# A change to a kernel

A Trainium2 kernel in raw Bass. Each change is traced through the code before it is run; then its result is given, and at the end why.

## The inputs

From the reference program:

~~~python
D_MODEL = 1024
BATCH = 1
SEQ = 256
DEPTH = 1
DEC_BATCH = 8
DEC_SEQ = 1
PAST_LEN = 1024
PAGE_SIZE = 128
POOL_WINDOWS = (2, 4, 8, 16)
N_POOL_GROUPS = len(POOL_WINDOWS)
POOL_GROUP_DIM = D_MODEL // 8
D_POOL = N_POOL_GROUPS * POOL_GROUP_DIM
POOL_STATE_LEN = max(POOL_WINDOWS) - 1
HEAD_DIM = 64
N_HEADS = D_MODEL // 128
D_ATT = N_HEADS * HEAD_DIM
Q_BLOCK = 128
FORGET_BIAS_INIT = 3.0
N_BRANCHES = 2
D_IN = D_POOL + 3 * D_ATT + N_HEADS + N_BRANCHES * D_MODEL
N_EXPERT_GROUPS = 4
EXPERTS_PER_GROUP = 8
N_EXPERTS = N_EXPERT_GROUPS * EXPERTS_PER_GROUP
TOP_K_IN_GROUP = 2
D_EXPERT = D_MODEL // 2
RMS_EPS = 1e-6
kernel_name = 'hybrid_pool_fox_hmoe_step'
~~~

The reference program's inputs, by name, type and shape:

~~~text
x_prompt: float32 [1, 256, 1024]
x_sample: float32 [8, 1, 1024]
cache_k: float32 [1, 80, 128, 8, 64]
cache_v: float32 [1, 80, 128, 8, 64]
cache_logf: float32 [1, 80, 128, 8]
state_pool: float32 [1, 8, 15, 512]
page_table: int32 [8, 8]
norm_mix: float32 [1, 1024]
w_in: float32 [1, 1024, 4104]
b_forget: float32 [1, 8]
w_pool: float32 [1, 4, 128, 128]
pool_scale: float32 [1, 512]
w_up_pool: float32 [1, 512, 1024]
w_up_att: float32 [1, 512, 1024]
w_out: float32 [1, 1024, 1024]
norm_ffn: float32 [1, 1024]
w_router_group: float32 [1, 1024, 4]
b_router_group: float32 [1, 4]
w_router_expert: float32 [1, 4, 1024, 8]
b_router_expert: float32 [1, 4, 8]
w_gate: float32 [1, 32, 1024, 512]
w_up: float32 [1, 32, 1024, 512]
w_down: float32 [1, 32, 512, 1024]
norm_final: float32 [1024]
~~~

## The kernel

This version passes the check below. Parts that the changes do not touch are left out, as marked.

~~~python
import numpy as np
import concourse.bass as bass
from concourse import mybir
from contextlib import ExitStack
F32 = mybir.dt.float32
I32 = mybir.dt.int32
ALU = mybir.AluOpType
ACT = mybir.ActivationFunctionType
AX = mybir.AxisListType
P = 128
D = 1024
DK = D // P
SEQ = 256
PB = SEQ // P
NS = 8
TOK = SEQ + NS
TPAD = SEQ + 32
HEADS, HD = 8, 64
DC = HEADS * HD
CC = DC // P
PAGES, ROWS = 8, 128
NPHYS = 80
WINDOWS = (2, 4, 8, 16)
PLEN = 15
GROUPS, PER_GROUP = 4, 8
EXPERTS = GROUPS * PER_GROUP
# ... lines 27 to 31 left out
C_U, C_Q, C_K, C_V = 0, 1, 2, 3
W_FORGET = 4 * DC
W_GATE = W_FORGET + HEADS
NT = 2 * DK
GPS = DC // P
CAP = 32
RANKS = 288
MAXOVER = 2 * TOK // CAP
# ... lines 40 to 45 stand in the diff
    inside = (t >= s) & (t - s < w)
    own = (s == t).astype(np.float64)
    first = inside / np.minimum(t + 1, w) - own
    full = inside / w - own
    before = ((t + P - s) < w)[:, :PLEN] / w
# ... lines 51 to 57 left out
def constants():
# ... lines 59 to 69 left out
    mask[:, P:] = np.where(t <= s, 0.0, -BIG)
    other = np.zeros((P, NS))
# ... lines 72 to 77 stand in the diff
        "ones": np.ones((P, P)),
# ... lines 79 to 81 left out
        "first": np.tile(np.arange(EXPERTS, 0, -1.0), (P, 1)),
        "expert": np.tile(np.arange(EXPERTS) * 1.0, (P, 1)),
# ... lines 84 to 95 stand in the diff
    for name, a in parts.items():
# ... lines 97 to 99 left out
def build(nc, t):
    early, late, poolc, _ = constants()
    (ce, ne), (cl, nl), (cp, np_) = columns(early), columns(late), columns(poolc)
    ctx = ExitStack()
    with ctx:
        def sb(name, shape, dt=F32):
            return ctx.enter_context(nc.sbuf_tensor(name, shape, dt))
        def sem(name):
            return ctx.enter_context(nc.semaphore(name))
        ring = sb("ring", [P, NSLOT * SLOT + P])
        slot = [ring[:, n * SLOT:(n + 1) * SLOT] for n in range(NSLOT)]
        tok = slot[6].rearrange("p (b c n) -> p b c n", b=PB, c=4)
        qT = slot[7][:, 0:1024].rearrange("p (c n) -> p c n", c=CC)
        kT = slot[7][:, 1024:2048].rearrange("p (c n) -> p c n", c=CC)
        attT = slot[7][:, 2048:2048 + CC * TOK].rearrange("p (c n) -> p c n", c=CC)
# ... lines 115 to 123 left out
        cea = sb("cea", [P, ne])
        cla = sb("cla", [P, nl])
        E = {n: cea[:, a:b] for n, (a, b) in ce.items()}
        L = {n: cla[:, a:b] for n, (a, b) in cl.items()}
        ident = E["ident"]
        nmix = sb("nmix", [P, DK])
        nffn = sb("nffn", [P, DK])
        pay = sb("pay", [P, 12], I32)
        wf = sb("wf", [P, DK, HEADS])
        wre = sb("wre", [P, GROUPS, DK * PER_GROUP])
        wrg = sb("wrg", [P, DK * GROUPS])
        wr = sb("wr", [P, DK, EXPERTS + GROUPS])
        br = sb("br", [EXPERTS + GROUPS, 1])
# ... lines 137 to 142 left out
        hmax, hsum, hinv = stat[:, 0:2], stat[:, 2:4], stat[:, 4:6]
        nmax, rden, dsc = stat[0:NS, 6:7], stat[0:NS, 7:8], stat[:, 8:16]
        rowsq = sb("rowsq", [P, 3, 1])
        root = sb("root", [P, 3, 1])
        rowt = sb("rowt", [P, 3, 1])
# ... lines 148 to 150 left out
        def carve(n, base=None):
            if base is not None:
                at[0] = base
            at[0] += n
            assert at[0] <= NFRONT, at[0]
            return front[:, at[0] - n:at[0]]
# ... lines 157 to 162 left out
        probs = probs_all[:, 0:6 * P].rearrange("p (i n) -> p i n", i=2)
        probsT = probs_all[:, 6 * P:]
# ... lines 165 to 192 left out
        ra = carve(3 * 32).rearrange("p (b n) -> p b n", b=3)
        rb = carve(3 * 32).rearrange("p (b n) -> p b n", b=3)
        em = carve(3 * 32).rearrange("p (b n) -> p b n", b=3)
        e1 = carve(3 * 32).rearrange("p (b n) -> p b n", b=3)
        e2 = carve(3 * 32).rearrange("p (b n) -> p b n", b=3)
# ... lines 198 to 201 left out
        sqend = carve(D)
# ... lines 203 to 212 stand in the diff
        zeroI = sb("zeroI", [P, 1], I32)
        icolg = sb("icolg", [P, 1], I32)
# ... lines 215 to 217 left out
        bank = [ctx.enter_context(nc.psum_tensor(f"bank{i}", [P, 512], F32)) for i in range(8)]
        BIG0, BIG1, PART, SUM, QB, CHAIN, SCORES, TR = range(8)
        filled = [sem(f"bank{i}_filled") for i in range(8)]
        taken = [sem(f"bank{i}_taken") for i in range(8)]
# ... lines 222 to 242 stand in the diff
                PLAN.append((pieces[0][2], pieces.pop(0)[1]))
            PLAN.append(step)
# ... lines 245 to 250 stand in the diff
                b = (BIG0, BIG1)[big[0] % 2]
                big[0] += 1
            turn[label] = (b, fills[b])
            fills[b] += 1
        TPOSE = [(QB, 2, 0), (BIG0, 0, 0), (BIG1, 0, 1), (SCORES, 1, 0), (TR, 1, 1)]
        for i, (b, _, _) in enumerate(TPOSE):
            assign(b, "hT", 0, i)
        for step, a in PLAN:
# ... lines 259 to 267 stand in the diff
                assign(QB, "dq", a)
            elif step in ("dmax", "dshift", "datt"):
# ... lines 270 to 279 left out
            elif step in ("gate", "up", "merge"):
                assign(None, step, a)
            elif step == "head":
# ... lines 283 to 289 stand in the diff
                for i in range(4):
                    assign((BIG0, BIG1, SCORES, TR)[i], "out", i)
            elif step == "norm":
# ... lines 293 to 299 stand in the diff
                             "page_table_in", "page_index_in", "pool_weights_in", "router_in", "norm_final_in", "page_forgets_in"))
        out_tok, out_pool, out_y = sem("prompt_rows_written"), sem("outputs_written_by_pool"), sem("y_written")
        l_dve = sem("dve_link")
        s_sq, l_act, s_h, s_pad = sem("rough_roots_ready"), sem("act_link"), sem("rows_normalised"), sem("pads_set")
# ... lines 304 to 307 left out
        s_kprod = sem("key_products_ready")
# ... lines 309 to 316 stand in the diff
        s_xg, s_xt, s_xgT, s_gu, s_gusb, s_guT, s_sg, s_hE, s_dn, s_ysb, s_yst = (sem(n) for n in (
# ... lines 318 to 327 left out
        BLOCKS = ((2, NS), (0, P), (1, P))
        def count_full(*label):
            b, n = turn[label]
            return filled[b], n + 1
# ... lines 332 to 343 left out
        def load_matrix(eng, e, m, q):
            src = t[("w_gate", "w_up", "w_down")[m]][0, bass.ds(e, 1)]
            if m < 2:
                eng.dma_start(slot[q], src.rearrange("e (p k) f -> p (e k f)", p=P)).then_inc(s_slot[q], 16)
            else:
# ... lines 349 to 358 stand in the diff
        block = ctx.enter_context(nc.Block())
        @block.sync
        def _(sp):
# ... lines 362 to 364 left out
            for n, item in enumerate(STREAM):
# ... lines 366 to 373 left out
                elif kind in "KV":
                    if item == ("K", 0):
                        sp.wait_ge(in_ptab, 16)
                    for j in range(PAGES):
                        page = sp.value_load(ptab[0:1, a * PAGES + j:a * PAGES + j + 1], min_val=0, max_val=NPHYS - 1)
                        sp.dma_start(dst[:, j * DC:(j + 1) * DC],
                                     cache[kind][bass.ds(page, 1)].rearrange("g r n -> (g r) n")).then_inc(done, 16)
# ... lines 381 to 387 stand in the diff
                    sp.wait_ge(*count_full("pv", HEADS - 1))
                    sp.wait_ge(*count_full("pool", CC - 1))
# ... lines 390 to 410 left out
            def later_block(r):
# ... lines 412 to 414 left out
                    load_matrix(sp, e, mat, mat)
# ... lines 416 to 422 stand in the diff
            sp.dma_start(yload[:, 1], y_rows[P:2 * P]).then_inc(s_yl[2], 16)
# ... lines 424 to 433 left out
        def _(pool):
# ... lines 435 to 440 left out
            g.indirect_dma_start(lfp[0:NS * PAGES, :], None, t["cache_logf"][0].rearrange("g r h -> g (r h)"),
                                 bass.IndirectOffsetOnAxis(pidx[:, 0:1], 0), bounds_check=NPHYS - 1).then_inc(in_lfp, 16)
            pool.wait_ge(in_route, 16 * 6)
# ... lines 444 to 450 stand in the diff
                elif step == "proj" and a != C_Q:
# ... lines 452 to 454 left out
                    if a == C_U:
                        g.dma_start(t["new_pool_prompt"][0, 0], tok[P - PLEN:P, 1, C_U, :]).then_inc(out_tok, 16)
                        g.dma_start(t["new_pool_sample"][0, :, PLEN - 1, :], samp[0:NS, C_U, :]).then_inc(out_pool, 16)
                    else:
# ... lines 459 to 471 stand in the diff
            nought = pool.alloc_register("nought")
# ... lines 473 to 495 left out
            def later_block(r):
# ... lines 497 to 503 stand in the diff
            act.dma_start(nmix[:], t["norm_mix"][0].rearrange("(p k) -> p k", p=P)).then_inc(in_nm, 16)
            act.dma_start(pidx[:], t["page_table"].rearrange("b (j o) -> (b j) o", o=1)).then_inc(in_pidx, 16)
# ... lines 506 to 518 stand in the diff
            links = [0]
            def link(ins):
# ... lines 521 to 534 stand in the diff
            act.dma_start(state[0:NS * PLEN, :], t["state_pool"][0].rearrange("b j n -> (b j) n")).then_inc(in_pool, 16)
            act.dma_start(wpool[:], t["w_pool"][0].rearrange("g p n -> p g n")).then_inc(in_pool, 16)
            act.dma_start(pscale[:], t["pool_scale"][0].rearrange("(g p) -> p g", p=P), allow_slow_non_contiguous=True).then_inc(in_pool, 16)
            for step, a in PLAN:
                if step == "proj":
                    src = full("part", a)
# ... lines 541 to 543 left out
                    for b in range(PB):
                        src = full("proj", a, b)
                        s.copy(tok[:, b, a, :], src[:]).then_inc(taken[turn["proj", a, b][0]], 1)
                elif step == "forget":
                    act.wait_ge(s_fz, 1)
                    link(s.activation(f_e, f_z, ACT.Abs))
                    s.activation(f_e, f_e, ACT.Exp, scale=-1.0).then_inc(s_fexp, 1)
                    act.wait_ge(s_fw, 1)
# ... lines 552 to 557 stand in the diff
                    src = full("qk", a)[:].rearrange("p (c n) -> p c n", c=CC)
                    s.activation(out, src, ACT.Copy, scale=QSCALE if a < 2 else 1.0).then_inc(taken[TR], 1)
                elif step == "dq":
                    src = full("dq", a)
# ... lines 562 to 575 left out
                elif step == "pool":
# ... lines 577 to 581 left out
                    if a:
                        src = full("mix", a - 1)
                        if a == 1:
                            act.wait_ge(in_pool, 16 * 4)
                        s.activation(mixedT[:, a - 1], src[:, 0:TOK], ACT.Copy, scale=pscale[:, a - 1:a]).then_inc(taken[turn["mix", a - 1][0]], 1)
                elif step == "gate":
# ... lines 588 to 603 stand in the diff
                        act.wait_ge(filled[SUM], turn["osum", half][1])
                        s.copy(part[:], src[:]).then_inc(taken[turn["opart", half][0]], 1)
# ... lines 606 to 618 left out
                elif step == "route":
# ... lines 620 to 622 left out
# ... lines 623 to 631 stand in the diff
# ... lines 632 to 640 left out
        def _(dve):
            v = nc.vector
            links = [0]
            def link(ins):
                links[0] += 1
                ins.then_inc(l_dve, 1)
                dve.wait_ge(l_dve, links[0])
            def full(*label):
                dve.wait_ge(*count_full(*label))
                return bank[turn[label][0]]
# ... lines 651 to 665 stand in the diff
                for i, (k, b, half) in enumerate(TPOSE):
                    src = full("hT", which, i)
# ... lines 668 to 670 left out
                    else:
# ... lines 672 to 679 stand in the diff
            def run_plan():
                for step, a in PLAN:
                    if step == "proj":
                        v.tensor_copy(samp[0:NS, a, :], full("sum", a)[0:NS, :]).then_inc(taken[SUM], 1)
                    elif step == "forget":
                        dve.wait_ge(in_wf, 32)
                        v.tensor_scalar(f_z, full("forget")[0:HEADS, 0:TOK], bf[:, 0:1], None, ALU.add).then_inc(s_fz, 1)
# ... lines 687 to 701 left out
# ... lines 702 to 707 stand in the diff
                        v.tensor_copy(lft[0:NS, 2], src[0:NS, 32:40]).then_inc(taken[CHAIN], 1)
# ... lines 709 to 743 left out
                        link(v.tensor_reduce(nmax, full("dmax", a)[0:HEADS, 0:P], AX.X, ALU.max, negate=True))
                        v.tensor_scalar(dg, ident8, nmax, None, ALU.mult).then_inc(taken[CHAIN], 1)
                    elif step == "dshift":
                        v.tensor_tensor(sc, sc, full("dshift", a)[:, 0:HEADS].unsqueeze(1).to_broadcast([P, PAGES + 1, HEADS]), ALU.add).then_inc(taken[CHAIN], 1)
# ... lines 748 to 751 left out
                    elif step == "dsum":
# ... lines 753 to 755 left out
                        v.scalar_tensor_tensor(mk[0:NS].rearrange("p (h d) -> p h d", h=HEADS),
                                               full("dsum", a)[0:NS, :].rearrange("p (h d) -> p h d", h=HEADS), rden,
                                               ident8.unsqueeze(2).to_broadcast([NS, HEADS, HD]), ALU.mult, ALU.mult).then_inc(taken[SUM], 1)
# ... lines 759 to 782 stand in the diff
                    elif step == "merge":
                        dve.wait_ge(*count_taken("gate", DK + a))
                        dve.wait_ge(*count_taken("up", a))
                        v.scalar_tensor_tensor(gates[:, DK + a], gates[:, DK + a], 1.0, full("merge", a)[:, 0:TOK], ALU.add, ALU.mult).then_inc(taken[turn["merge", a][0]], 1)
# ... lines 787 to 795 left out
                    elif step == "norm":
                        for i, (b, n) in enumerate(BLOCKS):
# ... lines 798 to 803 stand in the diff
                            dve.wait_ge(*count_full("opart", half))
# ... lines 805 to 815 left out
            def route():
# ... lines 817 to 819 left out
                v.tensor_scalar(lgT[0:36, 0:TOK], full("logits")[0:36, 0:TOK], br[:, 0:1], None, ALU.add).then_inc(taken[PART], 1)
                v.tensor_copy(lg, full("logitsT")[:, 0:3 * 36].rearrange("p (b n) -> p b n", b=3)).then_inc(taken[SUM], 1)
# ... lines 822 to 830 left out
                first_of_equals(e2, em, r_m2, EXPERTS, ra)
# ... lines 832 to 844 stand in the diff
                link(v.tensor_tensor_scan(cs, ones8, over, 0.0, ALU.mult, ALU.add))
# ... lines 846 to 848 left out
                link(v.tensor_copy(blkI[0:1, 1:1 + MAXOVER], full("blocks")[0:1, 0:MAXOVER]))
# ... lines 850 to 854 left out
                link(v.tensor_scalar(r_ts, tex, 1.0, None, ALU.add))
# ... lines 856 to 864 stand in the diff
# ... lines 865 to 878 left out
                v.tensor_scalar(oidx[:], otab[:], 4.0, L["group"], ALU.mult, ALU.add).then_inc(s_oidx, 1)
# ... lines 880 to 884 left out
            for i, (b, n) in enumerate(BLOCKS):
                dve.wait_ge(s_yl[i], 16)
                link(v.scalar_tensor_tensor(x[0:n, b], yload[0:n, b, 0], wts[0:n, 0, b:b + 1], x[0:n, b], ALU.mult, ALU.add))
                v.scalar_tensor_tensor(x[0:n, b], yload[0:n, b, 1], wts[0:n, 1, b:b + 1], x[0:n, b], ALU.mult, ALU.add).then_inc(s_x3, 1)
# ... lines 889 to 895 stand in the diff
            m = nc.tensor
            def free(*label):
                b, n = turn[label]
                if n:
                    pe.wait_ge(taken[b], n)
                return bank[b]
# ... lines 902 to 917 left out
            for step, a in PLAN:
# ... lines 919 to 934 left out
                elif step == "forget":
                    out = free("forget")
                    pe.wait_ge(in_wf, 32)
# ... lines 938 to 943 stand in the diff
# ... lines 944 to 946 left out
                elif step == "pages":
                    out = free("pagesT")
                    pe.wait_ge(in_lfp, 16)
                    rows = lfp[0:NS * PAGES].rearrange("p (r h) -> p h r", h=HEADS)
# ... lines 951 to 956 stand in the diff
                    m.matmul(out[:], L["later"], lfT, start=True, stop=False)
# ... lines 958 to 1016 left out
                elif step == "gate":
# ... lines 1018 to 1020 left out
                    for k in range(DK):
# ... lines 1022 to 1027 stand in the diff
                            for i in range(4):
# ... lines 1029 to 1031 left out
                        for b, cols in ((0, slice(0, P)), (1, slice(P, 3 * P))):
                            n = (b + 1) * P
# ... lines 1034 to 1052 stand in the diff
                    if a == 0 and step == "up":
# ... lines 1054 to 1057 left out
                    src = mixedT if step == "up" else attT
# ... lines 1059 to 1082 left out
                elif step == "route":
# ... lines 1084 to 1097 left out
                    for b in range(3):
                        for c in range(b + 1):
                            m.matmul(out[:, 32 * b:32 * b + 32], L["earlier"] if c == b else ones, rr[:, c], start=c == 0, stop=c == b)
# ... lines 1101 to 1106 stand in the diff
            def expert(e, q, in_slots):
# ... lines 1108 to 1162 left out
~~~

## The check

Each version is built for the chip and then run in the instruction-level simulator with its race detector on. The run must end, and the outputs must be finite and agree with the reference within bounds. A version can fail by a data race, a semaphore race, a deadlock, NaN or inf, wrong values, a read of memory that it has not written, or a refusal by the build. The simulator fills memory that was never written with NaN and refuses most reads of bytes that still belong to an earlier tile.

## Change 1, to the kernel above

~~~diff
--- before.py
+++ after.py
@@ -40,6 +40,7 @@
 NONE = 65536
 SLOT = 4096
 NSLOT = 9
+PACE = 13
 FRONT = 6
 def band(w):
     s, t = np.arange(P)[:, None], np.arange(P)[None, :]
@@ -72,6 +73,8 @@
     other[:NS] = np.where(np.eye(NS) > 0, 0.0, -BIG)
     valid = np.ones((P, 3))
     valid[NS:, 2] = 0
+    token = (np.arange(3)[None, :, None] * P + p[:, None, None]) + np.zeros((1, 1, 2))
+    pay = np.stack([token, 2 * token + np.arange(2)[None, None, :]], -1)
     late = {
         "later": (s > t),
         "earlier": (s < t),
@@ -84,12 +87,13 @@
         "block": np.tile(np.arange(1, 9) * float(CAP), (P, 1)),
         "group": (p // 32)[:, None] * 1.0,
         "part": p[:, None] * 1.0,
+        "slots": np.tile(np.arange(CAP) * 1.0, (P, 1)),
+        "group4": (p // 32)[:, None] + 4.0 * NONE,
+        "pay": np.where((token < TOK)[..., None], pay - 1.0 * NONE, 0.0).reshape(P, 12),
     }
     bands = [band(w) for w in WINDOWS]
     pool = {name: np.concatenate([b[i] for b in bands], 1)
             for i, name in enumerate(("first", "full", "before", "state", "mine"))}
-    token = (np.arange(3)[None, :, None] * P + p[:, None, None]) + np.zeros((1, 1, 2))
-    pay = np.stack([token, 2 * token + np.arange(2)[None, None, :]], -1)
     return early, late, pool, pay.reshape(P, 12).astype(np.int32)
 def columns(parts):
     at, out = 0, {}
@@ -203,10 +207,12 @@
         r_gm, r_m1, r_m2, r_top, r_gs, r_ts, tex = (carve(3).unsqueeze(2) for _ in range(7))
         r_oh, r_t4, gex = (carve(3 * GROUPS).rearrange("p (b n) -> p b n", b=3) for _ in range(3))
         slotpos = carve(6).rearrange("p (b c) -> p b c", b=3)
+        rank = carve(6).rearrange("p (b c) -> p b c", b=3)
+        selE = carve(3 * 2 * 2 * EXPERTS).rearrange("p (b c i e) -> p b c i e", b=3, c=2, i=2)
+        selS = carve(3 * 2 * CAP).rearrange("p (b c s) -> p b c s", b=3, c=2)
         lst = carve(1)
         wts = sb("wts", [P, 2, 3])
         posI = sb("posI", [P, 3, 2], I32)
-        tabI = sb("tabI", [P, EXPERTS, 2], I32)
         gidx = sb("gidx", [P, 2, EXPERTS], I32)
         otab = sb("otab", [P, 2], I32)
         oidx = sb("oidx", [P, 2], I32)
@@ -222,21 +228,21 @@
         hs = nc.dram_tensor("h_scratch", [TOK * 4, 256], F32).ap()
         ys = nc.dram_tensor("y_scratch", [TOK * 2 * 4, 256], F32).ap()
         table = nc.dram_tensor("slot_table", [RANKS * EXPERTS, 2], I32).ap()
-        STREAM = [("w", C_Q), ("w", C_K), ("w", C_V), ("K", 0), ("V", 0), ("w", C_U), ("K", 1), ("V", 1), ("g", 0),
-                  ("K", 2), ("V", 2), ("g", 1), ("K", 3), ("V", 3), ("g", 2), ("K", 4), ("V", 4), ("g", 3),
-                  ("K", 5), ("V", 5), ("K", 6), ("V", 6), ("up", 0), ("K", 7), ("V", 7), ("up", 1), ("out", 0), ("out", 1)]
-        where = {item: n % FRONT for n, item in enumerate(STREAM)}
-        loaded, slot_count = {}, [0] * NSLOT
-        for item in STREAM:
-            slot_count[where[item]] += 16 * (PAGES if item[0] in "KV" else 1)
-            loaded[item] = slot_count[where[item]]
-        SLOT_BASE = list(slot_count)
-        PLAN = [("proj", C_Q), ("proj", C_K), ("forget", 0), ("proj", C_V), ("pages", 0)] + [("qk", i) for i in range(4)]
-        fill = ([("proj", C_U)] + [("pool", g) for g in range(CC + 1)] + [("gate", n) for n in range(NT)]
-                + [("head", n) for n in range(HEADS + 1)] + [("up", n) for n in range(DK)])
-        length = {"proj": 16, "pool": 1.5, "gate": 3.7, "head": 3, "up": 2}
-        pieces = sorted((2 + 13 * b + d, b, name) for b in range(NS) for name, d in
-                        (("dq", 0), ("dmax", 9), ("dshift", 11), ("dpv", 14), ("dsum", 18), ("datt", 20)))
+        PLAN = [("proj", C_Q), ("proj", C_K), ("forget", 0), ("proj", C_V), ("forgetT", 0), ("pages", 0), ("dq", 0)]
+        PLAN += [("qk", i) for i in range(4)] + [("bias", 0)]
+        fill = [("proj", C_U)]
+        rest = [("pool", g) for g in range(CC + 1)]
+        for n in range(NT):
+            rest.append(("gate", n))
+            if n % 2:
+                rest.append(("head", n // 2))
+            elif n >= 4:
+                rest.append(("pv", n // 2 - 2))
+        rest += [("up", 0), ("pv", HEADS - 2), ("head", HEADS), ("up", 1), ("up", 2), ("pv", HEADS - 1)] + [("up", n) for n in range(3, DK)]
+        fill += rest
+        length = {"proj": 17, "pool": 2.2, "gate": 3.6, "head": 2.2, "pv": 1, "up": 1.8}
+        pieces = sorted((PACE * b + d, b, name) for b in range(NS) for name, d in
+                        (("dq", 0), ("dmax", 9), ("dshift", 11), ("dpv", 14), ("dsum", 18), ("datt", 21)) if (name, b) != ("dq", 0))
         now = 0
         for step in fill:
             while pieces and pieces[0][0] <= now:
@@ -245,6 +251,24 @@
             now += length[step[0]]
         PLAN += [(name, b) for _, b, name in pieces]
         PLAN += [("merge", n) for n in range(DK)] + [("out", 0), ("norm", 0), ("route", 0)]
+        uses = {("w", c): (("proj", c), ("proj", c)) for c in range(4)}
+        uses.update({("g", n): (("gate", GPS * n), ("gate", GPS * n + GPS - 1)) for n in range(4)})
+        for b in range(NS):
+            uses["K", b] = ("dq", b), ("dq", b)
+            uses["V", b] = ("dpv", b), ("dpv", b)
+        uses["up", 0] = ("up", 0), ("up", DK - 1)
+        uses["up", 1] = ("merge", 0), ("merge", DK - 1)
+        uses["out", 0] = uses["out", 1] = ("out", 0), ("out", 0)
+        STREAM = sorted(uses, key=lambda item: PLAN.index(uses[item][0]))
+        where = {item: n % FRONT for n, item in enumerate(STREAM)}
+        loaded, slot_count = {}, [0] * NSLOT
+        for item in STREAM:
+            slot_count[where[item]] += 16 * (PAGES if item[0] in "KV" else 1)
+            loaded[item] = slot_count[where[item]]
+        SLOT_BASE = list(slot_count)
+        last_step = [max(PLAN.index(uses[i][1]) for i in STREAM if where[i] == q) for q in range(FRONT)]
+        last_step += [PLAN.index(("pv", HEADS - 1)), PLAN.index(("merge", DK - 1)), len(PLAN)]
+        FREED = sorted(range(NSLOT), key=lambda q: last_step[q])
         turn, fills, big = {}, [0] * 8, [0]
         def assign(b, *label):
             if b is None:
@@ -259,9 +283,13 @@
             if step == "proj":
                 assign(PART, "part", a), assign(SUM, "sum", a), assign(None, "proj", a, 0), assign(None, "proj", a, 1)
             elif step == "forget":
-                assign(CHAIN, "forget"), assign(CHAIN, "forgetT")
+                assign(CHAIN, "forget")
+            elif step == "forgetT":
+                assign(CHAIN, "forgetT")
             elif step == "pages":
-                assign(SCORES, "pagesT"), assign(SCORES, "bias")
+                assign(SCORES, "pagesT")
+            elif step == "bias":
+                assign(SCORES, "bias")
             elif step == "qk":
                 assign(TR, "qk", a)
             elif step == "dq":
@@ -283,7 +311,9 @@
                 if a < HEADS:
                     assign(SCORES, "scores", a)
                 if a:
-                    assign(TR, "pT", a - 1), assign(TR, "pv", a - 1)
+                    assign(TR, "pT", a - 1)
+            elif step == "pv":
+                assign(TR, "pv", a)
             elif step == "out":
                 for half in range(2):
                     assign((PART, QB)[half], "opart", half), assign(SUM, "osum", half)
@@ -293,7 +323,7 @@
                 for i, (b, _, _) in enumerate(TPOSE):
                     assign(b, "hT", 1, i)
             elif step == "route":
-                assign(PART, "logits"), assign(SUM, "logitsT"), assign(BIG0, "ranks"), assign(CHAIN, "blocks")
+                assign(PART, "logits"), assign(SUM, "logitsT"), assign(BIG0, "ranks"), assign(BIG1, "slots"), assign(CHAIN, "blocks")
         s_slot = [sem(f"slot{i}_loaded") for i in range(NSLOT)]
         in_xs, in_xp, in_ce, in_cl, in_nm, in_wf, in_ptab, in_pidx, in_pool, in_route, in_nf, in_lfp = (
             sem(n) for n in ("x_sample_in", "x_prompt_in", "early_consts_in", "late_consts_in", "norm_mix_in", "forget_weights_in",
@@ -309,8 +339,8 @@
         s_rmax, s_exp, s_probs, s_merge = sem("row_max_ready"), sem("prompt_exp_ready"), sem("probs_ready"), sem("branches_merged")
         s_hs, s_gsh, s_gex, s_tsh, s_tex = (sem(n) for n in (
             "h2_written", "group_logits_shifted", "group_exp_ready", "top_logits_shifted", "top_exp_ready"))
-        s_rr, s_pos, s_scat, s_tab, s_idx, s_none, s_clear = (sem(n) for n in (
-            "routed_ready", "positions_ready", "table_written", "table_read", "indices_ready", "sentinel_made", "table_cleared"))
+        s_rr, s_sel, s_pos, s_scat, s_idx, s_none, s_clear = (sem(n) for n in (
+            "routed_ready", "slot_factors_ready", "positions_ready", "table_written", "indices_ready", "sentinel_made", "table_cleared"))
         s_wr = sem("router_ready")
         s_otab, s_oidx = sem("later_table_read"), sem("later_indices_ready")
         s_lst, s_icg, s_icy = sem("blocks_listed"), sem("gather_index_ready"), sem("scatter_index_ready")
@@ -349,10 +379,11 @@
                 eng.dma_start(slot[q].rearrange("p (j n) -> p j n", j=FC), src.rearrange("e (j p) n -> p (e j) n", p=P)).then_inc(s_slot[q], 16)
         AFTER = [SLOT_BASE[m] + 16 * len(range(0, EXPERTS, 3)) for m in range(3)]
         by_block = table.rearrange("(j s e) c -> j s e c", s=CAP, e=EXPERTS)
-        def later_blocks(eng, step):
+        def later_blocks(eng, step, before=lambda: None):
             eng.wait_ge(*count_taken("blocks"))
             count = eng.value_load(blkI[0:1, 0:1], min_val=0, max_val=MAXOVER)
             with eng.If(count > 0):
+                before()
                 with eng.Fori(0, count) as r:
                     step(r)
             return count
@@ -381,7 +412,7 @@
                 else:
                     src = (t["w_up_pool"][0] if a == 0 else t["w_up_att"][0]) if kind == "up" else t["w_out"][0, a * DC:(a + 1) * DC]
                     sp.dma_start(dst.rearrange("p (k n) -> p k n", k=CC), src.rearrange("(k p) n -> p k n", p=P)).then_inc(done, 16)
-            for q in range(NSLOT):
+            for q in FREED:
                 if q < FRONT:
                     sp.wait_ge(*count_used([i for i in STREAM if where[i] == q][-1]))
                 elif q == 6:
@@ -416,7 +447,7 @@
                 j = sp.value_load(blkI[0:1, bass.ds(r + (1 + MAXOVER), 1)], min_val=0, max_val=7)
                 for q in range(4):
                     sp.dma_start(otab[CAP * q:CAP * (q + 1)], by_block[bass.ds(j + 1, 1), :, bass.ds(e, 1)].rearrange("j s e c -> (j s) (e c)")).then_inc(s_otab, 16)
-            n_later = later_blocks(sp, later_block)
+            n_later = later_blocks(sp, later_block, lambda: sp.wait_ge(s_scat, 16 * 6))
             sp.wait_ge(s_yst, 16 * n_later + 16 * EXPERTS)
             sp.dma_start(yload[0:NS, 2], y_rows[SEQ:TOK]).then_inc(s_yl[0], 16)
             sp.dma_start(yload[:, 0], y_rows[0:P]).then_inc(s_yl[1], 16)
@@ -444,7 +475,7 @@
             g.tensor_copy(wr[:, :, 0:EXPERTS].rearrange("p k (g e) -> p k g e", g=GROUPS), wre[:].rearrange("p g (k e) -> p k g e", k=DK)).then_inc(s_wr, 1)
             g.tensor_copy(wr[:, :, EXPERTS:], wrg[:].rearrange("p (k g) -> p k g", k=DK)).then_inc(s_wr, 1)
             for step, a in PLAN:
-                if step == "forget":
+                if step == "forgetT":
                     pool.wait_ge(*count_taken("forgetT"))
                     g.dma_start(t["new_logf_prompt"][0, 0].rearrange("(b p) n -> p b n", p=P), lft[:, 0:2]).then_inc(out_pool, 16)
                     g.dma_start(t["new_logf_sample"][0, :, 0], lft[0:NS, 2]).then_inc(out_pool, 16)
@@ -459,13 +490,6 @@
                         k = "k" if a == C_K else "v"
                         g.dma_start(t[f"new_{k}_prompt"][0, 0].rearrange("(b p) h d -> p b (h d)", p=P), tok[:, :, a, :]).then_inc(out_tok, 16)
                         g.dma_start(t[f"new_{k}_sample"][0, :, 0].rearrange("b h d -> b (h d)"), samp[0:NS, a, :]).then_inc(out_pool, 16)
-            pool.wait_ge(s_clear, 16)
-            pool.wait_ge(s_pos, 1)
-            for b in (2, 0, 1):
-                n = NS if b == 2 else P
-                for c in range(2):
-                    g.indirect_dma_start(table, bass.IndirectOffsetOnAxis(posI[0:n, b, c:c + 1], 0),
-                                         pay[0:n, 4 * b + 2 * c:4 * b + 2 * c + 2], None, bounds_check=RANKS * EXPERTS - 1).then_inc(s_scat, 16)
             pool.wait_ge(s_zero, 1)
             pool.wait_ge(s_hs, 16 * 2)
             pool.wait_ge(s_idx, 1)
@@ -497,7 +521,15 @@
                 pool.wait_ge(s_oidx, r + 1)
                 gather(r + EXPERTS, oidx[:, 0:1])
                 scatter(r + EXPERTS, oidx[:, 1:2])
-            later_blocks(pool, later_block)
+            def scatter_table():
+                pool.wait_ge(s_clear, 16)
+                pool.wait_ge(s_pos, 1)
+                for b in range(3):
+                    n = NS if b == 2 else P
+                    for c in range(2):
+                        g.indirect_dma_start(table, bass.IndirectOffsetOnAxis(posI[0:n, b, c:c + 1], 0),
+                                             pay[0:n, 4 * b + 2 * c:4 * b + 2 * c + 2], None, bounds_check=RANKS * EXPERTS - 1).then_inc(s_scat, 16)
+            later_blocks(pool, later_block, scatter_table)
         @block.scalar
         def _(act):
             s = nc.scalar
@@ -506,13 +538,6 @@
             act.dma_start(ptab[:], t["page_table"].rearrange("(o b) j -> o (b j)", o=1)).then_inc(in_ptab, 16)
             act.dma_start(wf[:], w_in[:, W_FORGET:W_FORGET + HEADS].rearrange("(p k) n -> p k n", p=P)).then_inc(in_wf, 16)
             act.dma_start(bf[:], t["b_forget"].rearrange("o n -> n o")).then_inc(in_wf, 16)
-            act.dma_start(cla[:], t["c_late"]).then_inc(in_cl, 16)
-            act.dma_start(nffn[:], t["norm_ffn"][0].rearrange("(p k) -> p k", p=P)).then_inc(in_route, 16)
-            act.dma_start(wre[:], t["w_router_expert"][0].rearrange("g (p k) e -> p g (k e)", p=P)).then_inc(in_route, 16)
-            act.dma_start(wrg[:], t["w_router_group"][0].rearrange("(p k) g -> p (k g)", p=P)).then_inc(in_route, 16)
-            act.dma_start(br[0:EXPERTS], t["b_router_expert"][0].rearrange("g (e o) -> (g e) o", o=1)).then_inc(in_route, 16)
-            act.dma_start(br[EXPERTS:EXPERTS + GROUPS], t["b_router_group"].rearrange("o n -> n o")).then_inc(in_route, 16)
-            act.dma_start(pay[:], t["c_pay"]).then_inc(in_route, 16)
             def full(*label):
                 act.wait_ge(*count_full(*label))
                 return bank[turn[label][0]]
@@ -521,14 +546,23 @@
                 links[0] += 1
                 ins.then_inc(l_act, 1)
                 act.wait_ge(l_act, links[0])
+            squared = [0]
             def mean_square(b, n, out):
-                link(s.activation(out[0:n, :], x[0:n, b, :], ACT.Square, scale=D ** -0.5, accum_out=rowsq[0:n, b]))
-                link(s.activation(root[0:n, b], rowsq[0:n, b], ACT.Ln, bias=cea[0:n, ne - 1:ne]))
-                s.activation(root[0:n, b], root[0:n, b], ACT.Exp, scale=-0.5).then_inc(s_sq, 1)
-            act.wait_ge(in_ce, 16)
+                if squared[0]:
+                    act.wait_ge(s_sq, squared[0])
+                squared[0] += 1
+                s.activation(out[0:n, :], x[0:n, b, :], ACT.Square, scale=D ** -0.5, accum_out=rowsq[0:n, b]).then_inc(s_sq, 1)
+            act.wait_ge(s_pad, 4)
             for b, n in BLOCKS:
                 act.wait_ge(*((in_xs, 16) if b == 2 else (in_xp, 16)))
                 mean_square(b, n, sqout)
+            act.dma_start(cla[:], t["c_late"]).then_inc(in_cl, 16)
+            act.dma_start(nffn[:], t["norm_ffn"][0].rearrange("(p k) -> p k", p=P)).then_inc(in_route, 16)
+            act.dma_start(wre[:], t["w_router_expert"][0].rearrange("g (p k) e -> p g (k e)", p=P)).then_inc(in_route, 16)
+            act.dma_start(wrg[:], t["w_router_group"][0].rearrange("(p k) g -> p (k g)", p=P)).then_inc(in_route, 16)
+            act.dma_start(br[0:EXPERTS], t["b_router_expert"][0].rearrange("g (e o) -> (g e) o", o=1)).then_inc(in_route, 16)
+            act.dma_start(br[EXPERTS:EXPERTS + GROUPS], t["b_router_group"].rearrange("o n -> n o")).then_inc(in_route, 16)
+            act.dma_start(pay[:], t["c_pay"]).then_inc(in_route, 16)
             for i in range(len(TPOSE)):
                 act.wait_ge(*count_full("hT", 0, i))
             act.dma_start(cpa[:], t["c_pool"]).then_inc(in_pool, 16)
@@ -552,6 +586,7 @@
                     s.activation(f_ln, f_w, ACT.Ln).then_inc(s_fln, 1)
                 elif step == "pages":
                     s.copy(lfT, full("pagesT")[:]).then_inc(taken[SCORES], 1)
+                elif step == "bias":
                     s.copy(biasd, full("bias")[:]).then_inc(taken[SCORES], 1)
                 elif step == "qk":
                     out = (qT, kT)[a // 2][:, :, (a % 2) * P:(a % 2 + 1) * P]
@@ -588,16 +623,16 @@
                     src = full("gate", a)
                     s.activation(gates[:, a], src[:, 0:TOK], ACT.Tanh, scale=0.5).then_inc(taken[turn["gate", a][0]], 1)
                 elif step == "head":
+                    if a:
+                        src = full("pT", a - 1)
+                        if a >= 2:
+                            act.wait_ge(*count_full("pv", a - 2))
+                        s.copy(probsT, src[:, 0:3 * P]).then_inc(taken[TR], 1)
                     if a < HEADS:
                         act.wait_ge(s_rmax, a + 1)
                         pr = probs[:, a % 2]
                         s.activation(pr[:, 0:P], pr[:, 0:P], ACT.Exp, bias=hmax[:, 0:1], accum_out=hsum[:, 0:1]).then_inc(s_exp, 1)
                         s.activation(pr[:, P:3 * P], pr[:, P:3 * P], ACT.Exp, bias=hmax[:, 1:2], accum_out=hsum[:, 1:2]).then_inc(s_exp, 1)
-                    if a:
-                        src = full("pT", a - 1)
-                        if a >= 2:
-                            act.wait_ge(*count_full("pv", a - 2))
-                        s.copy(probsT, src[:, 0:3 * P]).then_inc(taken[TR], 1)
                 elif step == "out":
                     for half in range(2):
                         src = full("opart", half)
@@ -623,9 +658,6 @@
                     s.activation(gex, gex, ACT.Exp).then_inc(s_gex, 1)
                     act.wait_ge(s_tsh, 1)
                     s.activation(tex, tex, ACT.Exp).then_inc(s_tex, 1)
-                    act.wait_ge(s_scat, 16 * 6)
-                    for q in range(4):
-                        act.dma_start(tabI[32 * q:32 * q + CAP], table[0:CAP * EXPERTS].rearrange("(s e) c -> s e c", e=EXPERTS)).then_inc(s_tab, 16)
             def hidden(n):
                 act.wait_ge(s_gu, n + 1)
                 s.copy(gu, bank[SUM][:, 0:256]).then_inc(s_gusb, 1)
@@ -651,15 +683,18 @@
             v.memset(hT[:, :, TOK:TPAD], 0.0).then_inc(s_pad, 1)
             v.memset(pex, 0.0).then_inc(s_pad, 1)
             v.memset(snew, -BIG).then_inc(s_pad, 1)
-            def refine_root(b, n):
-                r, a, t2 = root[0:n, b], rowsq[0:n, b], rowt[0:n, b]
+            v.memset(rowsq[:], 1.0).then_inc(s_pad, 1)
+            def roots(b, e):
+                a, r, t2 = rowsq[:, b:e], root[:, b:e], rowt[:, b:e]
                 link(v.tensor_scalar(a, a, EPS, None, ALU.add))
-                link(v.tensor_tensor(t2, r, r, ALU.mult))
-                link(v.tensor_tensor(t2, t2, a, ALU.mult))
-                link(v.tensor_scalar(t2, t2, -0.5, 1.5, ALU.mult, ALU.add))
-                link(v.tensor_tensor(r, r, t2, ALU.mult))
+                link(v.tensor_scalar(r.bitcast(I32), a.bitcast(I32), 1, None, ALU.logical_shift_right))
+                link(v.tensor_scalar(r.bitcast(I32), r.bitcast(I32), -1.0, float(0x5f3759df), ALU.mult, ALU.add))
+                link(v.tensor_scalar(a, a, -0.5, None, ALU.mult))
+                for _ in range(3):
+                    link(v.tensor_tensor(t2, r, r, ALU.mult))
+                    link(v.tensor_tensor(t2, t2, a, ALU.mult))
+                    link(v.scalar_tensor_tensor(r, t2, 1.5, r, ALU.add, ALU.mult))
             def normalise(b, n):
-                refine_root(b, n)
                 v.tensor_scalar(h[0:n, b].rearrange("t (k p) -> t p k", k=DK), x[0:n, b].rearrange("t (p k) -> t p k", k=DK), root[0:n, b], None,
                                 ALU.mult).then_inc(s_h, 1)
             def transposed(which, norm):
@@ -672,8 +707,9 @@
                         ks = slice(4 * half, 4 * half + 4)
                         v.tensor_tensor(hT[:, ks, b * P:(b + 1) * P], src[:].rearrange("p (k t) -> p k t", k=4),
                                         norm[:, ks].unsqueeze(2).to_broadcast([P, 4, P]), ALU.mult).then_inc(taken[k], 1)
-            for i, (b, n) in enumerate(BLOCKS):
-                dve.wait_ge(s_sq, i + 1)
+            dve.wait_ge(s_sq, 3)
+            roots(0, 3)
+            for b, n in BLOCKS:
                 normalise(b, n)
             dve.wait_ge(in_nm, 16)
             transposed(0, nmix)
@@ -702,6 +738,7 @@
                         link(v.memset(f_w, 1.0))
                         link(v.tensor_tensor_scan(f_e[:, 0:SEQ], f_w[:, 0:SEQ], lf8[:, 0:SEQ], 0.0, ALU.mult, ALU.add))
                         v.tensor_scalar(cneg, f_e[:, 0:SEQ], -1.0, None, ALU.mult).then_inc(s_lf, 1)
+                    elif step == "forgetT":
                         src = full("forgetT")
                         link(v.tensor_scalar(cq, src[:, 0:16].rearrange("p (b n) -> p b n", b=2), -1.0, None, ALU.mult))
                         link(v.tensor_copy(lft[:, 0:2], src[:, 16:32].rearrange("p (b n) -> p b n", b=2)))
@@ -759,24 +796,24 @@
                     elif step == "datt":
                         v.tensor_copy(attT[:, :, SEQ + a], full("datt", a)[:, 0:CC]).then_inc(taken[CHAIN], 1)
                     elif step == "head":
+                        if a:
+                            pr = probs[:, (a - 1) % 2]
+                            dve.wait_ge(s_exp, 2 * a)
+                            link(v.reciprocal(hinv, hsum))
+                            v.tensor_scalar(pr[:, 0:P], pr[:, 0:P], hinv[:, 0:1], None, ALU.mult)
+                            v.tensor_scalar(pr[:, P:3 * P], pr[:, P:3 * P], hinv[:, 1:2], None, ALU.mult).then_inc(s_probs, 1)
                         if a < HEADS:
                             src, pr = full("scores", a), probs[:, a % 2]
                             if a >= 2:
                                 dve.wait_ge(*count_full("pT", a - 2))
-                            if a:
-                                dve.wait_ge(s_exp, 2 * a)
                             v.scalar_tensor_tensor(pr[:, 0:P], src[:, 0:P], cq[:, 0, a:a + 1], L["mask"][:, P:2 * P], ALU.add, ALU.add)
                             v.scalar_tensor_tensor(pr[:, P:3 * P], src[:, P:3 * P], cq[:, 1, a:a + 1], L["mask"], ALU.add, ALU.add).then_inc(taken[SCORES], 1)
                             dve.wait_ge(*count_taken("scores", a))
                             v.tensor_reduce(hmax[:, 0:1], pr[:, 0:P], AX.X, ALU.max, negate=True)
                             v.tensor_reduce(hmax[:, 1:2], pr[:, P:3 * P], AX.X, ALU.max, negate=True).then_inc(s_rmax, 1)
-                            dve.wait_ge(s_exp, 2 * a + 2)
-                            link(v.reciprocal(hinv, hsum))
-                            v.tensor_scalar(pr[:, 0:P], pr[:, 0:P], hinv[:, 0:1], None, ALU.mult)
-                            v.tensor_scalar(pr[:, P:3 * P], pr[:, P:3 * P], hinv[:, 1:2], None, ALU.mult).then_inc(s_probs, 1)
-                        if a:
-                            r = HD * ((a - 1) % 2)
-                            v.tensor_copy(attT[r:r + HD, (a - 1) // 2, 0:SEQ], full("pv", a - 1)[r:r + HD, 0:SEQ]).then_inc(taken[TR], 1)
+                    elif step == "pv":
+                        r = HD * (a % 2)
+                        v.tensor_copy(attT[r:r + HD, a // 2, 0:SEQ], full("pv", a)[r:r + HD, 0:SEQ]).then_inc(taken[TR], 1)
                     elif step == "up":
                         dve.wait_ge(*count_taken("gate", a))
                         v.scalar_tensor_tensor(hT[:, a, 0:TOK], gates[:, a], 1.0, full("up", a)[:, 0:TOK], ALU.add, ALU.mult).then_inc(taken[turn["up", a][0]], 1)
@@ -798,6 +835,7 @@
                             dve.wait_ge(s_sq, 4 + i)
                             if i == 0:
                                 dve.wait_ge(s_merge, DK)
+                            roots(b, b + 1)
                             normalise(b, n)
                         dve.wait_ge(in_route, 16 * 6)
                         for half in range(2):
@@ -832,13 +870,20 @@
                 link(v.tensor_tensor(rr, e1, e2, ALU.add))
                 v.tensor_tensor(rr, rr, L["valid"].unsqueeze(2).to_broadcast([P, 3, EXPERTS]), ALU.mult).then_inc(s_rr, 1)
                 v.tensor_tensor(tex, r_m2, r_m1, ALU.subtract).then_inc(s_tsh, 1)
-                ranks = full("ranks")
-                link(v.scalar_tensor_tensor(rb, ranks[:, 0:96].rearrange("p (b n) -> p b n", b=3), float(EXPERTS),
-                                            L["expert"].unsqueeze(1).to_broadcast([P, 3, EXPERTS]), ALU.mult, ALU.add))
+                link(v.tensor_copy(rb, full("ranks")[:, 0:96].rearrange("p (b n) -> p b n", b=3)))
+                ranks = bank[BIG0]
                 for c, e in enumerate((e1, e2)):
-                    link(v.tensor_tensor(e, e, rb, ALU.mult))
-                    link(v.tensor_reduce(slotpos[:, :, c], e, AX.X, ALU.add))
-                v.tensor_copy(posI[:], slotpos).then_inc(s_pos, 1)
+                    link(v.tensor_tensor(ra, e, rb, ALU.mult))
+                    link(v.tensor_reduce(rank[:, :, c], ra, AX.X, ALU.add))
+                    for i in range(2):
+                        v.tensor_tensor(selE[:, :, c, i], e, L["pay"].rearrange("p (b c i) -> p b c i", b=3, c=2)[:, :, c, i:i + 1].to_broadcast([P, 3, EXPERTS]), ALU.mult)
+                v.tensor_tensor(selS, L["slots"].unsqueeze(1).unsqueeze(1).to_broadcast([P, 3, 2, CAP]),
+                                rank.unsqueeze(3).to_broadcast([P, 3, 2, CAP]), ALU.is_equal).then_inc(s_sel, 1)
+                v.tensor_scalar(gidx[:].rearrange("p i e -> p (i e)"), full("slots")[:, 0:2 * EXPERTS], 4.0, L["group4"], ALU.mult, ALU.add).then_inc(s_idx, 1)
+                for c, e in enumerate((e1, e2)):
+                    link(v.tensor_tensor(ra, e, L["expert"].unsqueeze(1).to_broadcast([P, 3, EXPERTS]), ALU.mult))
+                    link(v.tensor_reduce(slotpos[:, :, c], ra, AX.X, ALU.add))
+                v.scalar_tensor_tensor(posI[:], rank, float(EXPERTS), slotpos, ALU.mult, ALU.add).then_inc(s_pos, 1)
                 link(v.tensor_tensor(over.rearrange("p (e j) -> p e j", j=8), ranks[:, 96:128].unsqueeze(2).to_broadcast([P, EXPERTS, 8]),
                                      L["block"].unsqueeze(1).to_broadcast([P, EXPERTS, 8]), ALU.is_gt))
                 link(v.memset(ones8, 1.0))
@@ -856,9 +901,6 @@
                 link(v.tensor_tensor(r_gs, r_gs, r_ts, ALU.mult))
                 link(v.reciprocal(wts[:, 0].unsqueeze(2), r_gs))
                 link(v.tensor_tensor(wts[:, 1].unsqueeze(2), wts[:, 0].unsqueeze(2), tex, ALU.mult))
-                dve.wait_ge(s_tab, 16 * 4)
-                v.tensor_scalar(gidx[:, 0], tabI[:, :, 0], 4.0, L["group"], ALU.mult, ALU.add)
-                v.tensor_scalar(gidx[:, 1], tabI[:, :, 1], 4.0, L["group"], ALU.mult, ALU.add).then_inc(s_idx, 1)
             run_plan()
             nq = nffn[:].rearrange("p (g c) -> p c g", c=2)
             def block_rows(n, first=False):
@@ -889,7 +931,7 @@
             dve.wait_ge(in_nf, 16)
             for i, (b, n) in enumerate(BLOCKS):
                 dve.wait_ge(s_sq, 7 + i)
-                refine_root(b, n)
+                roots(b, b + 1)
                 v.scalar_tensor_tensor(x[0:n, b], x[0:n, b], root[0:n, b], normf[0:n], ALU.mult, ALU.mult).then_inc(s_fin, 1)
         @block.tensor
         def _(pe):
@@ -938,6 +980,7 @@
                     for k in range(DK):
                         last = m.matmul(out[0:HEADS, 0:TOK], wf[:, k], hT[:, k, 0:TOK], start=k == 0, stop=k == DK - 1)
                     last.then_inc(filled[CHAIN], 1)
+                elif step == "forgetT":
                     out = free("forgetT")
                     pe.wait_ge(s_lf, 1)
                     for b in range(PB):
@@ -951,6 +994,7 @@
                     for hh in range(HEADS):
                         last = m.transpose(out[:, 64 * hh:64 * hh + 64], rows[:, hh], ident[0:64, 0:64])
                     last.then_inc(filled[SCORES], 1)
+                elif step == "bias":
                     out = free("bias")
                     pe.wait_ge(in_cl, 16)
                     pe.wait_ge(s_lfd, 1)
@@ -1022,6 +1066,13 @@
                         last = m.matmul(out[:, 0:TOK], w[:, k, cols], hT[:, k, 0:TOK], start=k == 0, stop=k == DK - 1)
                     last.then_inc(filled[turn["gate", a][0]], 1)
                 elif step == "head":
+                    if a:
+                        out = free("pT", a - 1)
+                        pe.wait_ge(s_probs, a)
+                        pr = probs[:, (a - 1) % 2]
+                        for i in range(3):
+                            last = m.transpose(out[:, i * P:(i + 1) * P], pr[:, i * P:(i + 1) * P], ident)
+                        last.then_inc(filled[TR], 1)
                     if a < HEADS:
                         out = free("scores", a)
                         if a == 0:
@@ -1034,19 +1085,13 @@
                             m.matmul(out[:, cols], qT[r, c, b * P:(b + 1) * P], kT[r, c, 0:n], start=True, stop=False)
                             last = m.matmul(out[:, cols], onehot, cneg[:, 0:n], start=False, stop=True)
                         last.then_inc(filled[SCORES], 1)
-                    if a:
-                        out = free("pT", a - 1)
-                        pe.wait_ge(s_probs, a)
-                        pr = probs[:, (a - 1) % 2]
-                        for i in range(3):
-                            last = m.transpose(out[:, i * P:(i + 1) * P], pr[:, i * P:(i + 1) * P], ident)
-                        last.then_inc(filled[TR], 1)
-                        out = free("pv", a - 1)
-                        hd = slice((a - 1) * HD, a * HD)
-                        r = slice(HD * ((a - 1) % 2), HD * ((a - 1) % 2) + HD)
-                        m.matmul(out[r, 0:P], tok[:, 0, C_V, hd], probsT[:, 0:P], start=True, stop=True)
-                        m.matmul(out[r, P:SEQ], tok[:, 0, C_V, hd], probsT[:, P:2 * P], start=True, stop=False)
-                        m.matmul(out[r, P:SEQ], tok[:, 1, C_V, hd], probsT[:, 2 * P:3 * P], start=False, stop=True).then_inc(filled[TR], 1)
+                elif step == "pv":
+                    out = free("pv", a)
+                    hd = slice(a * HD, (a + 1) * HD)
+                    r = slice(HD * (a % 2), HD * (a % 2) + HD)
+                    m.matmul(out[r, 0:P], tok[:, 0, C_V, hd], probsT[:, 0:P], start=True, stop=True)
+                    m.matmul(out[r, P:SEQ], tok[:, 0, C_V, hd], probsT[:, P:2 * P], start=True, stop=False)
+                    m.matmul(out[r, P:SEQ], tok[:, 1, C_V, hd], probsT[:, 2 * P:3 * P], start=False, stop=True).then_inc(filled[TR], 1)
                 elif step in ("up", "merge"):
                     w = wait_loaded(pe, "up", int(step == "merge")).rearrange("p (k n) -> p k n", k=CC)
                     out = free(step, a)
@@ -1101,6 +1146,14 @@
                     for c in range(3):
                         last = m.matmul(out[:, 96:128], ones, rr[:, c], start=c == 0, stop=c == 2)
                     last.then_inc(filled[BIG0], 1)
+                    out = free("slots")
+                    pe.wait_ge(s_sel, 1)
+                    pairs = [(b, c) for b in range(3) for c in range(2)]
+                    for q in range(4):
+                        for b, c in pairs:
+                            last = m.matmul(out[CAP * q:CAP * (q + 1), 0:2 * EXPERTS], selS[:, b, c], selE[:, b, c].rearrange("p i e -> p (i e)"),
+                                            start=(b, c) == pairs[0], stop=(b, c) == pairs[-1])
+                    last.then_inc(filled[BIG1], 1)
                     out = free("blocks")
                     pe.wait_ge(s_lst, 1)
                     m.matmul(out[0:1, 0:MAXOVER], lst, ident[:, 0:MAXOVER], start=True, stop=True).then_inc(filled[CHAIN], 1)
~~~

### Trace

1. Inventory, in the diff's order.
- Constants: `PACE`; late columns `slots`, `group4` and an fp32 `pay`.
- Carves `rank`, `selE`, `selS` (6+384+192 columns); `tabI` removed.
- `PLAN`, `STREAM` and `FREED` rebuilt; new steps `forgetT`, `bias`, `pv`.
- Turns: `slots` on BIG1; `pv` on TR is its own step.
- Semaphores: `s_tab` out, `s_sel` in.
- `later_blocks` gains `before`; the table scatter moves inside the `If`; SP waits `s_scat` there.
- ACT: DMAs moved after the squares; `in_ce` wait gone; `s_pad` 4 added; one Square per block increments `s_sq`; head reordered; table reads gone.
- DVE: `rowsq` memset; `roots` by shift and Newton; head reordered; one-hot routing.
- PE: head reordered, `pv` split out, a `slots` matmul added.

2. `s_sq` counts. ACT increments once per `mean_square`: 1..3 initially, 4..6 in norm, 7..9 at the end. DVE waits 3, `4 + i`, `7 + i`, which match. Before each later Square, ACT waits `s_sq >= squared[0]`, so `sqout` is not overwritten early. The memset of `rowsq` precedes the Squares by `act.wait_ge(s_pad, 4)`; the four printed memsets raise it to 4 with no dependency on ACT.

3. Arithmetic of `roots`. The shift is bitwise on int32. Then `-1*i + 0x5f3759df` runs in fp32, whose rounding near 1.6e9 is 128 units of bit pattern, a relative error near 1e-5. With `a = -0.5*(ms+eps)`, each pass computes `(r*r*a + 1.5)*r`, and three passes reach fp32 accuracy. Each dependent instruction is linked.

4. Are the unused rows safe? `roots(0, 3)` covers all 128 partitions, and block 2 has only rows 0..7 from ACT. Rows 8..127 hold 1.0 from the memset and leave as about -0.5. In norm, `roots(2, 3)` runs on them again: a = -0.499999, bits near 0xBEFFFFDE, shifted to 0x5F7FFFEF. The magic minus that is about -0x48A610, bits 0xFFB759F0, which is an fp32 NaN. The Newton steps then read NaN in `root[8:128, 2]`. Who consumes it? `normalise` takes `root[0:n, b]` with n = 8, and the final scale also takes `root[0:n, b]`. `rowsq` itself goes to +0.25 and the last call is finite. The NaN therefore reaches no output. It matters only if intermediate values are tested; the stated check requires finite outputs.

5. Head order on hand trips. At a=0: scores 0, row maxima, exps to `s_exp` 2. At a=1: DVE waits 2, takes the reciprocal, scales and raises `s_probs` to 1, then handles scores 1. PE transposes pT 0 after `s_probs` 1, then issues scores 1. ACT copies pT 0, then computes exp 1 after `s_rmax` 2, which DVE raises after reading `hsum`. A single `hsum` is safe, and `hmax` is rewritten only after `s_exp` 2a.

6. Does ACT's wait for `count_full("pv", a - 2)` deadlock? At n=4 pv 0 precedes n=5 head 2; at n=14 pv 5 precedes n=15 head 7; then pv 6, head 8, pv 7. Every wait names an earlier step. TR fills alternate pT, pv, each with its taker, and `free("pv")` waits for ACT's `probsT` copy.

7. Stream reuse. Item n+6 waits for item n's last use. A `g` span is about 21 time units and contains about four K or V first uses, below six. The `up` span starts at about 109, after dpv 7 at 105. No item needed before a last use sits six places later. `FREED` follows last uses, so expert loads wait in a satisfiable order.

8. Early plan. `forget` raises `s_lf`; `forgetT` on PE comes after the V projection, and Pool's stores follow at `forgetT`. `dq` 0 stands before `bias`. PE, ACT and DVE walk the same plan, and the `dq` lines are mostly left out; the printed ones show no reverse wait.

9. Removed `in_ce` wait on ACT. Its only printed use, the Ln bias from `cea`, is gone. PE needs `ident`; its own wait is in unprinted lines, so nothing can be concluded there.

10. Slot matmul. `selS[:, b, c]` is [128, 32] and `selE` is [128, 64]; outputs lie at partitions 32q, columns 0..63. Per the Trainium skill's PSUM page, a first matmul clears only its bank and quadrant, so four successive groups do not disturb one another. A filled slot sums to `value - 65536`; times 4 plus `group + 4*65536` gives `4*value + group`, exact in fp32. An empty slot gives `262144 + group`, out of bounds as a sentinel. Invalid tokens carry payload 0.

11. Waits around it. The final `selS` increments `s_sel` after the in-order `selE` writes; `rank` writes are linked. PE waits `s_sel`, and DVE then waits `full("slots")`. `s_idx` now fires before DVE reads `ranks[:, 96:128]` from BIG0. Can expert matmuls overwrite it? PE first issues `blocks` after `pe.wait_ge(s_lst, 1)`, and the list follows `over`, so PE reaches the experts after both reads. Pool's gather may start earlier; its destination is unprinted.

12. Table path. `posI = rank*32 + slotpos` is the old value. Pool waits `s_clear` and `s_pos`, scatters six times and raises `s_scat` to 96, and SP's `before` waits 96 before reading. Both branches test the same count. `in_route` still totals six DMAs. Space: `assert at[0] <= NFRONT` has unprinted totals.

13. Weighing. The riskiest new access is the full-partition `roots(b, b + 1)` in norm, which makes a NaN in unused rows; `root[0:n, b]` keeps it out of the results. A check of intermediates would make it E. Next come the early `s_idx`, closed for PSUM by `s_lst`, and the unprinted `ident` wait. The forecast is a pass, with a real reserve for that NaN.

Verdict before the run: it passes the check (chance of passing: 64 in 100).

### Result

The version produced NaN or inf.

~~~text
NonfiniteError: root has 120 nan elements, 93.75%
~~~

## Trying a fix

Step 4 found this: its rows 8..127 of block 2 are the message's 120 of 128 `root` elements, 93.75%. The trace misjudged only the check, which tests intermediates. Both later `roots(b, b + 1)` calls must stop at `n` rows; the final one shares the slip.

~~~diff
--- before.py
+++ after.py
@@ -685,6 +685,6 @@
             v.memset(snew, -BIG).then_inc(s_pad, 1)
             v.memset(rowsq[:], 1.0).then_inc(s_pad, 1)
-            def roots(b, e):
-                a, r, t2 = rowsq[:, b:e], root[:, b:e], rowt[:, b:e]
+            def roots(b, e, n=P):
+                a, r, t2 = rowsq[0:n, b:e], root[0:n, b:e], rowt[0:n, b:e]
                 link(v.tensor_scalar(a, a, EPS, None, ALU.add))
                 link(v.tensor_scalar(r.bitcast(I32), a.bitcast(I32), 1, None, ALU.logical_shift_right))
@@ -836,5 +836,5 @@
                             if i == 0:
                                 dve.wait_ge(s_merge, DK)
-                            roots(b, b + 1)
+                            roots(b, b + 1, n)
                             normalise(b, n)
                         dve.wait_ge(in_route, 16 * 6)
@@ -932,5 +932,5 @@
             for i, (b, n) in enumerate(BLOCKS):
                 dve.wait_ge(s_sq, 7 + i)
-                roots(b, b + 1)
+                roots(b, b + 1, n)
                 v.scalar_tensor_tensor(x[0:n, b], x[0:n, b], root[0:n, b], normf[0:n], ALU.mult, ALU.mult).then_inc(s_fin, 1)
         @block.tensor
~~~

The first call still covers all rows, where the memset gives a finite root. Later calls touch only rows whose `rowsq` ACT has just rewritten, so no negative bit pattern is shifted. Counts, links and space stay as they were. The main risk is a fault hidden after the norm step, in the one-hot routing, the early `s_idx` or the table path, none of which this run has confirmed. Chance of passing: 80 in 100.

The patched version passed the check.

The run confirms the three hunks together; the patched version was not run on a chip. The patch cures the fault and adds no wait. That ACT has just rewritten the rows of the later calls rests partly on left-out lines: `mean_square` is printed, but its calls for the norm step and for the final scale are not. "The trace misjudged only the check" is too narrow: step 4 also misjudged a value, since the second `EPS` leaves about -0.4999995. The final call would have been finite in the failing version, but it needs `n` once the `norm` call is sliced. Writing the -0.5 product elsewhere than `rowsq` should also serve; that was not run.

## Why change 1 failed

A helper must not run again on rows where an earlier call left an input that it cannot take. Here `link(v.tensor_scalar(a, a, -0.5, None, ALU.mult))` leaves the rows that nobody refreshes near -0.5, and the shift and subtraction of the next call make a NaN bit pattern of that. The check lists "NaN or inf" as failures. Before the change, `refine_root` sliced `root[0:n, b]` and `rowsq[0:n, b]`, so it never touched rows 8..127 of block 2. Each printed consumer takes `root[0:n, b]`, so a chip would likely give the same outputs (not run).

The trace in hindsight. Step 4 derived this NaN and then discarded it with "the stated check requires finite outputs". The check as printed also lists "NaN or inf" among the ways to fail, without limiting it to outputs, so the derived NaN should have counted as a failure. Step 13 repeated the mistake by naming the failing access as the riskiest one and closing it with `root[0:n, b]`.

Step 4 also has a number wrong: with `EPS` taken as 1e-6, the value after the second addition is about -0.4999995, not -0.499999, so its bits are near 0xBEFFFFEF rather than 0xBEFFFFDE. It also applied the magic as an exact integer, although step 3 had noted the fp32 rounding: the shifted 0x5F7FFFF7 rounds to 0x5F800000, the magic to 0x5F375A00, and their difference has bits 0xFFB75A00, still a NaN pattern. Its claim that the last call is finite holds for the failing version. The trace named no second definite fault, and the patched version passed.

To carry over. When a helper that overwrites its own input is widened from the valid rows to all partitions, work its later calls through by hand on the rows that nobody refreshes. Under this check a NaN in such rows fails the run once the helper's own steps read it, even if no later consumer does.
